# A change to a kernel

A Trainium2 kernel in raw Bass. Each change is traced through the code before it is run; then its result is given, and at the end why.

## The inputs

From the reference program:

~~~python
D_MODEL = 1024
BATCH = 1
SEQ = 256
DEPTH = 2
DEC_BATCH = 1
DEC_SEQ = 256
PAST_LEN = 128
GLA_HEADS = 4
GLA_DK = 64
GLA_DV = 128
GLA_KW = GLA_HEADS * GLA_DK
GLA_WIDTH = GLA_HEADS * GLA_DV
GLA_GATE_RANK = 16
GLA_GATE_TEMP = 16.0
GLA_CHUNK = 64
HY_WIDTH = D_MODEL - GLA_WIDTH
HY_ORDER = 2
HY_DIRS = 2
HY_SHORT = 3
HY_BANDS = 8
HY_EMB = 1 + 2 * HY_BANDS
HY_FFN = 64
HY_N_FILT = HY_ORDER * HY_DIRS * HY_WIDTH
HY_FAST_DECAY = 0.3
HY_SLOW_DECAY = 1.5
HY_DECAY_TARGET = 1e-2
D_FF = -(-8 * D_MODEL // (3 * 256)) * 256
NORM_EPS = 1e-6
IN_SIZES = (GLA_KW, GLA_KW, GLA_WIDTH, GLA_WIDTH, 2 * GLA_GATE_RANK, (HY_ORDER + 1) * HY_WIDTH)
IN_WIDTH = sum(IN_SIZES)
kernel_name = "hybrid_gla_hyena_encoder"
_drawn_inputs = setup_inputs
def setup_inputs(seed: int = 0) -> dict:
    key = jax.random.key(seed)
    keys = jax.random.split(key, 26)
    def nrm(i, shape, scale):
        return scale * jax.random.normal(keys[i], shape, jnp.float32)
    L = DEPTH
    return {
        'x_prompt': nrm(0, (BATCH, SEQ, D_MODEL), 1.0),
        'x_sample': nrm(1, (DEC_BATCH, DEC_SEQ, D_MODEL), 1.0),
        'norm_mix': 1.0 + nrm(2, (L, D_MODEL), 0.02),
        'w_in': nrm(3, (L, D_MODEL, IN_WIDTH), D_MODEL ** -0.5),
        'gla_wg_f': nrm(4, (L, GLA_GATE_RANK, GLA_KW), GLA_GATE_RANK ** -0.5),
        'gla_bg_f': nrm(5, (L, GLA_KW), 0.1),
        'gla_wg_b': nrm(6, (L, GLA_GATE_RANK, GLA_KW), GLA_GATE_RANK ** -0.5),
        'gla_bg_b': nrm(7, (L, GLA_KW), 0.1),
        'gla_norm': 1.0 + nrm(8, (L, GLA_DV), 0.02),
        'hy_conv_w': nrm(9, (L, HY_SHORT, (HY_ORDER + 1) * HY_WIDTH), 0.5),
        'hy_conv_b': nrm(10, (L, (HY_ORDER + 1) * HY_WIDTH), 0.02),
        'hy_w1': nrm(11, (L, HY_EMB, HY_FFN), HY_EMB ** -0.5),
        'hy_b1': nrm(12, (L, HY_FFN), 0.1),
        'hy_freq1': 1.0 + nrm(13, (L, HY_FFN), 0.02),
        'hy_w2': nrm(14, (L, HY_FFN, HY_FFN), HY_FFN ** -0.5),
        'hy_b2': nrm(15, (L, HY_FFN), 0.1),
        'hy_freq2': 1.0 + nrm(16, (L, HY_FFN), 0.02),
        'hy_w3': nrm(17, (L, HY_FFN, HY_N_FILT), 0.01),
        'hy_skip': nrm(18, (L, HY_ORDER, HY_WIDTH), 0.1),
        'hy_norm': 1.0 + nrm(19, (L, HY_WIDTH), 0.02),
        'w_out': nrm(20, (L, D_MODEL, D_MODEL), D_MODEL ** -0.5),
        'norm_ffn': 1.0 + nrm(21, (L, D_MODEL), 0.02),
        'w_gate': nrm(22, (L, D_MODEL, D_FF), D_MODEL ** -0.5),
        'w_up': nrm(23, (L, D_MODEL, D_FF), D_MODEL ** -0.5),
        'w_down': nrm(24, (L, D_FF, D_MODEL), D_FF ** -0.5),
        'norm_final': 1.0 + nrm(25, (D_MODEL,), 0.02),
    }
def setup_inputs(seed=0):
    import zlib
    import numpy as np
    out = dict(_drawn_inputs(seed))
    spreads = {}
    factors = {'gla_bg_f': 3.488,
     'gla_bg_b': 3.5,
     'gla_norm': 5.228,
     'hy_freq1': 3.156,
     'hy_freq2': 2.682,
     'hy_norm': 2.991,
     'norm_ffn': 2.913,
     'norm_final': 2.812}
    for name, (base, spread) in spreads.items():
        noise = np.random.default_rng([zlib.crc32(name.encode()), seed]).standard_normal(out[name].shape)
        drawn = base * np.exp(spread * noise) if base else spread * noise
        out[name] = jnp.asarray(drawn.astype(out[name].dtype))
    for name, factor in factors.items():
        out[name] = (out[name] * factor).astype(out[name].dtype)
    return out
~~~

## The kernel

This version passes the check below. Parts that the changes do not touch are left out, as marked.

~~~python
import math
from contextlib import ExitStack
import numpy as np
import concourse.bass as bass
from concourse import mybir
F32 = mybir.dt.float32
F32R = mybir.dt.float32r
U8 = mybir.dt.uint8
ALU = mybir.AluOpType
ACT = mybir.ActivationFunctionType
P = 128
D_MODEL, SEQ, NSEQ, DEPTH = 1024, 256, 2, 2
TOK = SEQ * NSEQ
HEADS, DK, DV, RANK, TEMP = 4, 64, 128, 16, 16.0
HY, ORDERS = 512, 2
EMB, FFN_HY = 17, 64
D_FF = 2816
EPS = 1e-6
KT = D_MODEL // P
FT = D_FF // P
# ... lines 21 to 25 left out
U_DOWN = U_OUT + KT
UNITS = U_DOWN + FT
# ... lines 28 to 37 left out
OUT_BANKS = ((2, 3), (4, 5), (0, 1), (6, 7))
DOWN_BANKS = ((6, 7), (0, 1), (2, 3), (4, 5))
START_BANKS = ((0, 1), (2, 3), (6, 7), (4, 5))
LEVELS = (128, 64, 32, 16, 8, 4, 2, 1)
MASKED = (16, 8, 4, 2, 1)
BLOCK = 64
NEAR = 2 * MASKED[0]
# ... lines 45 to 47 left out
FACT = 6
# ... lines 49 to 61 left out
C_CW = 0
# ... lines 63 to 73 left out
C_MISC = C_W2 + P
C_W3 = C_MISC + ORDERS * HY
N_PAR = C_W3 + ORDERS * HY
# ... lines 77 to 80 left out
K_WIN = K_INV + 4 * P
N_CST = K_WIN + 2 * HY
COMPS = 4
F_NET1, F_NET2 = 3, 7
F_HALVES = {13 + n: (n // 4, n // 2 % 2, n % 2) for n in range(8)}
SPARE = 5
# ... lines 87 to 89 left out
ITEMS = OPENING + tuple((m, p + d) for p in range(EARLY, FT)
                        for m, d in (("m6", 0), ("m5", 0), ("m7", 0), ("m1", 1), ("m2", 1), ("m4", 0), ("m3", 0))
                        if p + d < FT and (m, p + d) != OPENING[-2])
LAST = FT - 1
CLOSING = (("m6", LAST), ("m3", LAST - 1), ("m7", LAST), ("m5", LAST), ("m4", LAST), ("m3", LAST))
ITEMS = ITEMS[:-len(CLOSING)] + CLOSING
N_ITEMS = len(ITEMS)
NUMBER = {item: j for j, item in enumerate(ITEMS)}
# ... lines 98 to 103 stand in the diff
REST_RANK = [sum(rest_on_vector(i) == rest_on_vector(j) for i in range(j + 1)) for j in range(N_ITEMS)]
N_VECTOR = sum(rest_on_vector(j) for j in range(N_ITEMS))
def raw_room(p):
    return "spec" if p == 1 else "u" if p == 0 or p % 2 else "ring"
# ... lines 108 to 113 left out
def chain_bank(p):
    return (2, 3, 5)[p] if p < 3 else 2 + (p + 1) % 2
def chain_before(p):
    return None if p < 3 else p - 3 if p < 5 else p - 2
def fourth_bank(p):
    return 7 if p and p % 2 == 0 else 4
# ... lines 120 to 132 left out
class Signal:
    def __init__(self, sem, per_layer):
        self.sem, self.per_layer = sem, per_layer
    def at(self, L, n):
        return L * self.per_layer + n
class Steps:
    def __init__(self, sem):
        self.sem, self.n = sem, 0
    def next(self):
        self.n += 1
        return self.n
def build(nc, x_d, units_d, pairs_d, par_d, cst_d, mask_d, gain_d, y_d):
    with ExitStack() as ctx:
        base = (nc.sbuf_base + 63) // 64 * 64
        place = [base]
        def sb(name, cols, dt=F32, at=None):
            size = cols * (1 if dt == U8 else 4)
            off = at
            if at is None:
                off = place[0]
                place[0] += (size + 31) // 32 * 32
            return nc.alloc_sbuf_tensor_at(name, [P, cols], dt, offset=off)
        def sem(name):
            return ctx.enter_context(nc.semaphore(name))
# ... lines 157 to 164 left out
        par = sb("par", N_PAR)
        xs_at = place[0]
        xs = sb("xs", 2 * D_MODEL)[:, :].rearrange("p (r d) -> p r d", r=2)
        gain_at = place[0]
# ... lines 169 to 176 left out
        silu = sb("silu", 3 * SEQ, at=xs_at)[:, :].rearrange("p (r t) -> p r t", r=3)
        u2 = sb("u2", 2 * SEQ, at=xs_at + 12 * SEQ)[:, :].rearrange("p (r t) -> p r t", r=2)
        u3 = sb("u3", 2 * SEQ, at=xs_at + 20 * SEQ)[:, :].rearrange("p (r t) -> p r t", r=2)
# ... lines 180 to 199 left out
        spec = sb("spec", (COMPS + 2) * HY)[:, :].rearrange("p (f c) -> p f c", f=COMPS + 2)
        query_at = place[0]
        query = (sb("query0", TOK)[:, :], sb("query1", TOK, at=gain_at + 4 * SEQ)[:, :])
        sel = sb("sel", 2)
        sign = sb("sign", 1)
        hid_n = sb("hid_n", SEQ, at=spec_at + 16 * HY)
        assert place[0] <= nc.sbuf_usable_end, (place[0], nc.sbuf_usable_end)
        net_at = u_at + 8 * 4 * TOK
        high_at = net_at - 4 * FT * TOK
        assert mix + 4 * FT * TOK <= high_at and high_at == vt_at - 8 * TOK
        hid_rooms = sb("hid", FT * TOK, at=mix)[:, :].rearrange("p (f t) -> p f t", f=FT)
        lo_rooms = sb("hid_lo", FT * TOK, F32R, at=mix)[:, :].rearrange("p (f t) -> p f t", f=FT)
        hi_rooms = sb("hid_hi", FT * TOK, F32R, at=high_at)[:, :].rearrange("p (f t) -> p f t", f=FT)
# ... lines 213 to 221 stand in the diff
        sum_hi, sum_lo = sum_parts[:, 0], sum_parts[:, 1]
        assert vt_at + 96 * SEQ == u_at
        keep = sb("keep", 8 * SEQ, at=u_at + 16 * TOK)[:, :].rearrange("p (k t) -> p k t", k=8)
        s4_raw = keep[:, 4:8]
        raws = {"u": u[:, 0:4], "spec": spec[:, 0:4], "ring": w_raw.rearrange("p r (b c) -> p (r b) c", c=BLOCK_COLS)}
        FIRST, SECOND = slice(0, SEQ), slice(SEQ, TOK)
        factor = {"m1": h_parts[:, :, 0:4, FIRST], "m2": h_parts[:, :, 4:8, FIRST],
                  "m4": h_parts[:, :, 4:8, SECOND], "m7": h_parts[:, :, 0:4, SECOND],
                  "m5": sum_parts[:, :, 0], "m6": sum_parts[:, :, 1], "m3": sum_parts[:, :, 2]}
        def lo_room(f):
            return (f + 14) % FT
        def hi_room(f):
            return 18 + f if f < 4 else f - 2 if f < 20 else f - 20
        ab = [t.rearrange("p (t k) c -> p t k c", t=2) for t in (spec[:, 0:COMPS], u[:, 8:12])]
        arg = sb("arg", SEQ, at=net_at)
        turn = sb("turn", SEQ, at=net_at + 4 * SEQ)
        hid1 = sb("hid1", SEQ, at=net_at + 8 * SEQ)
        hid_a = sb("hid_a", SEQ, at=gain_at)
# ... lines 240 to 257 left out
        win = cst[:, K_WIN:N_CST].rearrange("p (t c) -> p t c", t=2)
        ps = ctx.enter_context(nc.psum_tensor("ps", [P, 8, TOK], F32))
# ... lines 260 to 262 left out
        def item_tile(L, j, part):
            if j < ASIDE_ITEMS:
                room, n = w_aside[:, j // 2, part], j % 2
            else:
                b = PLACE["item", L, j] % BLOCKS
                room, n = (w_hi, w_lo)[part][:, b // 2], b % 2
            return room[:, BLOCK_COLS * n:BLOCK_COLS * n + BLOCK_COLS]
        def item_raw(j):
            m, p = ITEMS[j]
            raw = raws[raw_room(p)]
            if m in SUMS and p >= EARLY:
                return ps[:, {"m5": 0, "m7": 1, "m6": 6, "m4": 0}[m], :]
# ... lines 275 to 289 stand in the diff
            return ps[:, OUT_BANKS[tt][n], :].rearrange("p (k t) -> p k t", k=4)
        def net_bank(L, n):
            return 6 + n if L == 0 else SPARE
# ... lines 293 to 303 left out
        s_sign, s_spread, s_filt = sem("s_sign"), sem("s_spread"), sem("s_filt")
# ... lines 305 to 310 left out
        xsd = Signal(sem("s_xsd"), 2 * TT)
# ... lines 312 to 329 left out
        m1c = Signal(sem("s_m1c"), FT)
        u2c = Signal(sem("s_u2c"), FT)
        u3c = Signal(sem("s_u3c"), FT)
        gate1 = Signal(sem("s_gate1"), FT)
        silu1 = Signal(sem("s_silu1"), WIDE)
        silu2 = Signal(sem("s_silu2"), FT)
        up1 = Signal(sem("s_up1"), FT)
# ... lines 337 to 348 stand in the diff
        sqd = Signal(sem("s_sqd"), 2)
        sqa = Signal(sem("s_sqa"), 2)
# ... lines 351 to 366 left out
        turned = Signal(sem("s_turned"), 2)
        sine = Signal(sem("s_sine"), 2)
# ... lines 369 to 374 stand in the diff
        zp = Signal(sem("s_zp"), 4)
        zabs = Signal(sem("s_zabs"), 4)
# ... lines 377 to 412 left out
        pls = Steps(sem("s_pls"))
# ... lines 414 to 518 left out
        def _(act):
# ... lines 520 to 575 left out
            def x_round_keep(L, tt):
                for n in range(2):
                    bank = ps[:, OUT_BANKS[tt][n], :].rearrange("p (k t) -> p k t", k=4)
# ... lines 579 to 581 left out
            def last_rows_hi(L, tt):
                act.wait_ge(xt.sem, xt.at(2 * L + 1, 2 * tt + 2))
                nc.scalar.activation(h_hi[:, 4:8, tok(tt)], ps[:, OUT_BANKS[tt][1], :].rearrange("p (k t) -> p k t", k=4),
                                     ACT.Copy).then_inc(shi.sem, 1)
            def sum_round(L, dst, src, done):
                act.wait_ge(ssum.sem, ssum.at(L, done))
                nc.scalar.activation(dst, src, ACT.Copy).then_inc(shi.sem, 1)
            def copy_m1(L, p):
                if p >= WIDE:
# ... lines 591 to 598 stand in the diff
                    act.wait_ge(gate1.sem, gate1.at(L, p - 2))
                nc.scalar.activation(m1_of[:, p % 3], chain(p), ACT.Copy).then_inc(m1c.sem, 1)
            def copy_u2(L, p):
                act.wait_ge(prod_done.sem, prod_done.at(L, NUMBER["m6", p] + 1))
                if p >= WIDE:
                    if p == WIDE:
                        act.wait_ge(up2d.sem, up2d.at(L, WIDE))
                    elif p == WIDE + 1:
# ... lines 607 to 613 stand in the diff
                nc.scalar.activation(u2[:, p % 2], chain(p), ACT.Copy).then_inc(u2c.sem, 1)
            def copy_u3(L, p):
# ... lines 616 to 627 stand in the diff
                nc.scalar.activation(u3[:, p % 2], chain(p), ACT.Copy).then_inc(u3c.sem, 1)
            def copy_up(L, p):
                act.wait_ge(s_half[raw_room(p), 0], half_value(L, p))
# ... lines 631 to 633 left out
                else:
                    act.wait_ge(item_lo_v.sem, item_lo_v.at(L, REST_RANK[NUMBER["m7", p - 1]]))
                nc.scalar.activation(ps[:, 1, :], raws[raw_room(p)][:, 1], ACT.Copy).then_inc(upc.sem, 1)
            def silu_first(L, p):
                act.wait_ge(gate1.sem, gate1.at(L, p + 1))
# ... lines 639 to 650 stand in the diff
            def norm_ffn(L):
                b = 2 * L + 1
# ... lines 653 to 702 left out
            def hid_round(L, f):
                if f < 4:
                    act.wait_ge(hid1d.sem, hid1d.at(L, f + 1))
                    act.wait_ge(hid2d.sem, hid2d.at(L, f + 1))
                    act.wait_ge(slo_p.sem, slo_p.at(L, 4))
                else:
                    act.wait_ge(prod_done.sem, prod_done.at(L, N_ITEMS))
                    act.wait_ge(hid2d.sem, hid2d.at(L, FT if f >= 20 else f + 1))
                nc.scalar.activation(hi_rooms[:, hi_room(f)], hid_rooms[:, lo_room(f)], ACT.Copy).then_inc(hhi.sem, 1)
# ... lines 712 to 741 left out
            def round_tile(L, n):
                act.wait_ge(normed.sem, normed.at(L, n + 1))
                dst, src = (mg_hi[:, n], silu_r[:, n]) if n < HEADS else (mh_hi[:, n - HEADS], u[:, 8 + n - HEADS])
# ... lines 745 to 753 stand in the diff
                    if n % COMPS < 2:
                        act.wait_ge(kfp.sem, kfp.at(L, n + 1))
                        nc.scalar.activation(kf[:, n // COMPS, n % 2], ps[:, 6 + n % 2, :], ACT.Copy)\
                            .then_inc(kfc.sem, 1)
            def even_copy(L, n):
                if n % 2 == 0:
                    act.wait_ge(ufp.sem, ufp.at(L, n + 1))
                    nc.scalar.activation(prod, ps[:, 6:8, :], ACT.Copy).then_inc(ecp.sem, 1)
# ... lines 762 to 878 left out
            for L in range(DEPTH):
# ... lines 880 to 967 left out
                for p in range(EARLY, FT):
# ... lines 969 to 999 left out
                    if p + 2 < FT:
                        hi_item(L, NUMBER["m1", p + 2])
# ... lines 1002 to 1005 left out
                        copy_gate(L, p)
                    if p + 2 < FT:
# ... lines 1008 to 1015 stand in the diff
                        hid_round(L, f + 4)
                b, nxt = 2 * L + 2, L * UNITS + UNITS
                if L + 1 < DEPTH:
                    norm(b, nxt)
                else:
# ... lines 1021 to 1025 left out
                    nc.scalar.activation(x[:, TT - 1, half(1)], xs[:, 0, half(1)], ACT.Copy,
                                         scale=rs[:, TT - 1:TT]).then_inc(s_fin, 1)
        @block.gpsimd
        def _(pool):
# ... lines 1030 to 1039 left out
            def sum_rest(L, tt, done, lo, raw, hi, first):
                pool.wait_ge(shi.sem, shi.at(L, done))
                own = slice(P * (tt - 2), P * (tt - 2) + P)
                to = slice(P * (tt - 2 + first), P * (tt - 2 + first) + P)
                nc.gpsimd.tensor_tensor(lo[:, :, to], raw[:, :, own], hi[:, :, to].bitcast(F32),
                                        ALU.subtract).then_inc(slo_p.sem, 1)
            def reduce_rest(L, n, rows, part):
                t, k = arg[0:rows, :], turn[0:rows, :]
                magic = 1.5 * 2.0 ** 23
                if part == 0:
# ... lines 1050 to 1055 left out
                    pool.wait_ge(pls.sem, a)
                for c in (TURN_PARTS[:1], TURN_PARTS[1:2], TURN_PARTS[2:])[part]:
                    a = pls.next()
                    nc.gpsimd.tensor_scalar(hid_b[0:rows, :], k, c, None, ALU.mult).then_inc(pls.sem, 1)
                    pool.wait_ge(pls.sem, a)
                    a = pls.next()
                    nc.gpsimd.tensor_tensor(t, t, hid_b[0:rows, :], ALU.subtract).then_inc(pls.sem, 1)
                    pool.wait_ge(pls.sem, a)
# ... lines 1064 to 1088 stand in the diff
                                        hi_rooms[:, hi_room(f)].bitcast(F32), ALU.subtract).then_inc(hlo.sem, 1)
            def rest_tile(L, n):
                pool.wait_ge(ahi.sem, ahi.at(L, n + 1))
                if n < HEADS:
                    lo, src, hi = mg_lo[:, n], silu_r[:, n], mg_hi[:, n]
                else:
                    lo, src, hi = mh_lo[:, n - HEADS], u[:, 8 + n - HEADS], mh_hi[:, n - HEADS]
                nc.gpsimd.tensor_tensor(lo, src, hi.bitcast(F32), ALU.subtract).then_inc(alo.sem, 1)
# ... lines 1097 to 1121 left out
            for L in range(DEPTH):
# ... lines 1123 to 1150 left out
                lo_item(L, 11)
                sum_rest(L, 2, 9, sum_lo[:, 2], s4_raw, sum_hi[:, 2], 0)
# ... lines 1153 to 1175 stand in the diff
                        hid_rest(L, f + 4)
            pool.wait_ge(s_gain, 16 * (2 * DEPTH + 1))
            pool.wait_ge(xres.sem, xres.at(2 * DEPTH - 1, 2 * TT))
            nc.gpsimd.tensor_tensor(xs[:, 0, half(1)], x[:, TT - 1, half(1)], gain[:, half(1)], ALU.mult).then_inc(s_xg, 1)
        @block.vector
        def _(v):
# ... lines 1182 to 1193 left out
            def x_scale(b, tt):
# ... lines 1195 to 1208 left out
                for n in range(1 if last else 2):
                    to = xs[:, tt % 2, half(n)] if b < 2 * DEPTH else x[:, tt, half(n)]
# ... lines 1211 to 1237 left out
            def outer_sums(L, p):
# ... lines 1239 to 1245 left out
                    v.wait_ge(item_lo_v.sem, item_lo_v.at(L, REST_RANK[NUMBER["m4", p - 1]]))
                v.wait_ge(upc.sem, upc.at(L, p - EARLY + 1))
                a = dve.next()
                nc.vector.tensor_tensor(ps[:, 0, :], ps[:, 1, :], raw[:, 0], ALU.subtract).then_inc(dve.sem, 1)
                v.wait_ge(dve.sem, a)
                nc.vector.tensor_tensor(ps[:, 1, :], raw[:, 2], ps[:, 1, :], ALU.subtract).then_inc(t13.sem, 1)
                nc.vector.tensor_tensor(ps[:, 6, :], raw[:, 2], ps[:, 0, :], ALU.subtract).then_inc(t2.sem, 1)
            def fourth_sum(L, p):
                v.wait_ge(item_lo_v.sem, item_lo_v.at(L, REST_RANK[NUMBER["m5", p]]))
# ... lines 1255 to 1276 stand in the diff
                nc.vector.tensor_tensor(hid_rooms[:, lo_room(p), FIRST], fourth(p), silu[:, p % 3], ALU.mult)\
                    .then_inc(hid1d.sem, 1)
            def hidden_second(L, p):
                v.wait_ge(silu2.sem, silu2.at(L, p + 1))
                v.wait_ge(up2d.sem, up2d.at(L, p + 1))
                nc.vector.tensor_tensor(hid_rooms[:, lo_room(p), SECOND], chain(p), up2[:, p % 2], ALU.mult)\
# ... lines 1283 to 1291 stand in the diff
                v.wait_ge(shi.sem, shi.at(L, 1 if tt == 2 else 3))
                nc.vector.tensor_tensor(s3_raw[:, :, own], keep[:, 0:4, own], rows_of(tt, 0), ALU.subtract).then_inc(ssum.sem, 1)
                v.wait_ge(ssum.sem, ssum.at(L, done + 1))
                nc.vector.tensor_tensor(rows_of(tt, 0), rows_of(tt, 1), s3_raw[:, :, own], ALU.subtract).then_inc(ssum.sem, 1)
            def third_sum(L, tt, done):
                own = slice(P * (tt - 2), P * (tt - 2) + P)
# ... lines 1298 to 1400 left out
            def arg_of(L, n, rows, b, f):
                v.wait_ge(net.sem, net.at(L, n + 1))
                nc.vector.tensor_scalar(arg[0:rows, :], ps[0:rows, SPARE, SECOND], par[0:rows, b:b + 1], par[0:rows, f:f + 1],
                                        ALU.add, ALU.mult).then_inc(argd.sem, 1)
            def hidden_pair(L):
                v.wait_ge(sine.sem, sine.at(L, 2))
                nc.vector.memset(hid_a[FFN_HY:P, 0:1], 0.0).then_inc(hidab.sem, 1)
            def window(L, o, t):
                bank = w3_bank(L, 2 * t)
# ... lines 1410 to 1423 stand in the diff
                    v.wait_ge(zabs.sem, zabs.at(L, h + 1))
                    nc.vector.tensor_scalar(zneg[:, h], ps[:, 2 + h, :], par[:, C_BG + h:C_BG + h + 1], 0.0,
                                            ALU.add, ALU.min).then_inc(zmin.sem, 1)
                nc.vector.memset(bt.rearrange("p h (s t) -> p (h s) t", s=NSEQ)[DK:P, :, 0:1], 0.0)
            def evacuate(L, t):
# ... lines 1429 to 1431 left out
                scale, fwd, bwd = (DK ** -0.5, g2, g1) if kind == "q" else (1.0, g1, g2)
                for n in range(2):
                    h = 2 * i + n
                    rows = slice(DK * n, DK * n + DK)
# ... lines 1436 to 1438 left out
            def gate_sums(L, h):
                v.wait_ge(zln.sem, zln.at(L, h + 1))
                v.wait_ge(zmin.sem, zmin.at(L, h + 1))
                for s in range(NSEQ):
                    cols = slice(SEQ * s, SEQ * s + SEQ)
# ... lines 1444 to 1549 left out
            for L in range(DEPTH):
# ... lines 1551 to 1630 left out
                for p in range(EARLY, FT):
                    up_first(L, p - 1)
                    lo_item(L, NUMBER["m4", p])
                    if L + 1 < DEPTH:
                        if p == F_NET1 + 1:
                            v.wait_ge(s_par, 16 * (L + 2))
                            arg_of(L + 1, 0, FFN_HY, C_B1, C_F1)
                        if p == F_NET2 + 1:
                            arg_of(L + 1, 1, P, C_B2, C_F2)
                        if p == F_NET2 + 5:
                            hidden_pair(L + 1)
                    if p + 1 < FT:
# ... lines 1643 to 1652 stand in the diff
                    if p + 1 < LAST:
                        lo_item(L, NUMBER["m5", p + 1])
                        fourth_sum(L, p + 1)
                        lo_item(L, NUMBER["m7", p + 1])
                    elif p + 1 == LAST:
                        lo_item(L, NUMBER["m7", p + 1])
# ... lines 1659 to 1671 left out
        def _(pe):
            def passes(out, g, k, act_hi, act_lo, start, stop):
                hi, lo = (w_tile(g, part)[:, P * k:P * k + P] for part in range(2))
# ... lines 1675 to 1677 left out
            def rows(banks, g, act_hi, act_lo, start, stop, fresh=False):
                hi, lo = w_tile(g, 0), w_tile(g, 1)
# ... lines 1680 to 1695 left out
            def first_unit(b, g, bank, n, amid=None):
                pe.wait_ge(s_lo, g + 1)
                cols = slice(SEQ * n, SEQ * n + SEQ)
# ... lines 1699 to 1729 left out
            def filters(L, o, t):
                bank = w3_bank(L, 2 * t)
# ... lines 1732 to 1736 left out
                else:
                    pe.wait_ge(hidab.sem, hidab.at(L, 1))
                    pe.wait_ge(s_filt, 16)
                w3 = par[:, C_W3 + o * HY:C_W3 + (o + 1) * HY]
# ... lines 1741 to 1747 stand in the diff
                    pe.wait_ge(abr.sem, abr.at(L, 2 * o + t))
# ... lines 1749 to 1757 stand in the diff
                pe.wait_ge(rest_sem(j).sem, rest_sem(j).at(L, REST_RANK[j]))
                if m == "m1":
                    if p == 0:
                        pe.wait_ge(flo.sem, flo.at(L, 3))
                    elif p >= WIDE + 2:
                        pe.wait_ge(g2c.sem, g2c.at(L, chain_before(p) - WIDE + 1))
# ... lines 1764 to 1801 left out
                elif m == "m5":
# ... lines 1803 to 1806 left out
                    elif fourth_before(p) is not None:
                        pe.wait_ge(hid1d.sem, hid1d.at(L, fourth_before(p) + 1))
                    out, start = fourth(p), True
                else:
                    if p == 0:
                        pe.wait_ge(slo_p.sem, slo_p.at(L, 4))
                    pe.wait_ge(up2d.sem, up2d.at(L, p + 1))
                    out, start = fourth(p), False
# ... lines 1815 to 1830 stand in the diff
                for n in range(a, b):
                    if n % 4 == 0 and L == 0:
# ... lines 1833 to 1840 stand in the diff
                    elif o:
                        pe.wait_ge(kfs.sem, kfs.at(L, o))
                    nc.tensor.matmul(ps[:, 6 + n % 2, :], dft[:, n % 2, e], ab[o][:, e, n % 2], start=True, stop=True)\
                        .then_inc(kfp.sem, 1)
            def low_rank_gates(L):
                for h in range(HEADS):
                    if h == 0:
                        pe.wait_ge(glrt.sem, glrt.at(L, 1))
                    rows = slice(2 * RANK * h, 2 * RANK * h + 2 * RANK)
                    nc.tensor.matmul(ps[:, 2 + h, :], par[rows, C_Z:C_Z + P], glr_t[rows, :],
                                     start=True, stop=True).then_inc(zp.sem, 1)
            def level_step(L, h, p, levels):
# ... lines 1853 to 1868 left out
                if p == 1:
# ... lines 1870 to 1872 left out
                    for n in range(TT):
                        for e in range(0, P, NEAR):
                            cols = slice(P * n + e, P * n + e + NEAR)
# ... lines 1876 to 2028 left out
            for L in range(DEPTH):
# ... lines 2030 to 2087 left out
                product(L, 1)
                x_turn(b, TT - 1)
# ... lines 2090 to 2104 stand in the diff
                    pe.wait_ge(hlo.sem, hlo.at(L, f + 1))
                    for tt in range(TT):
                        if f == 0 and tt == 0 and L + 1 < DEPTH:
                            pe.wait_ge(abr.sem, abr.at(L + 1, 4))
                        if f == 0 and tt == 0:
                            pe.wait_ge(hid2d.sem, hid2d.at(L, FT - 1))
# ... lines 2111 to 2117 left out
                for tt in range(TT):
                    if L + 1 == DEPTH and tt == TT - 1:
                        for n in range(2):
                            out = ps[:, DOWN_BANKS[tt][n], :]
                            for f in range(FT - GROUP, FT):
                                hi, lo = (w_tile(L * UNITS + U_DOWN + f, part)[:, half(n)] for part in range(2))
# ... lines 2124 to 2161 left out
    win = np.exp(-pos[:, None] * deltas).reshape(P, -1)
# ... lines 2163 to 2178 left out
    cols = [np.tile(w_in[:, 1536:1568], (1, 4)) if kind == "glr" else w_in[:, first[kind] + P * i:first[kind] + P * i + P]
            for kind, i in KINDS]
    return np.concatenate([
        tiles(np.concatenate(cols, axis=1)), a["w_out"][L].reshape(KT, P, D_MODEL), a["w_down"][L].reshape(FT, P, D_MODEL),
# ... lines 2183 to 2187 left out
    par = np.zeros((P, N_PAR), np.float32)
# ... lines 2189 to 2203 left out
        rows = slice(FFN_HY * d, FFN_HY * (d + 1))
        par[rows, C_B2] = a["hy_b2"][L]
        par[rows, C_F2] = a["hy_freq2"][L]
# ... lines 2207 to 2235 left out
~~~

## The check

Each version is built for the chip and then run in the instruction-level simulator with its race detector on. The run must end, and the outputs must be finite and agree with the reference within bounds. A version can fail by a data race, a semaphore race, a deadlock, NaN or inf, wrong values, a read of memory that it has not written, or a refusal by the build. The simulator fills memory that was never written with NaN and refuses most reads of bytes that still belong to an earlier tile. The race detector takes semaphore waits and drains, with what follows from them, as order. Queue order serves between TensorE's matmuls and transposes, except in the row-tile case below; on another engine it does not order a compute instruction's write after an earlier compute instruction's read, whatever the distance. It also counts as data races, when nothing orders them, two engines on one PSUM bank and 32-partition quadrant, reads included; two matmuls from different row tiles of one tiling mode into one bank and quadrant; and two Pool instructions in which different Q7 cores both read or both write the same 16 partitions, the cores being counted from each operand's start partition. A wait on an engine's compute instruction covers its earlier compute instructions. Most reads of SBUF or PSUM bytes last written under another tensor's name are refused, padding included.

## Change 1, to the kernel above

~~~diff
--- before.py
+++ after.py
@@ -98,6 +98,8 @@
 ASIDE_ITEMS = 4
 SUMS = ("m5", "m6", "m7", "m4")
 WIDE = 4
+def wide(m, p):
+    return p >= WIDE and m in ("m1", "m6", "m7", "m4")
 def rest_on_vector(j):
     m, p = ITEMS[j]
     return j < ASIDE_ITEMS or (m in SUMS and p >= EARLY)
@@ -213,9 +215,9 @@
         m1_of = sb("m1_of", 3 * SEQ, at=high_at)[:, :].rearrange("p (r t) -> p r t", r=3)
         up2 = sb("up2", 2 * SEQ, at=query_at)[:, :].rearrange("p (r t) -> p r t", r=2)
         m1w = sb("m1w", 2 * TOK, at=high_at)[:, :].rearrange("p (r t) -> p r t", r=2)
-        u2w = sb("u2w", 2 * TOK, at=xs_at + 12 * SEQ)[:, :].rearrange("p (r t) -> p r t", r=2)
-        u3w = (sb("u3w0", TOK, at=gain_at + 8 * SEQ)[:, :], sb("u3w1", TOK, at=query_at)[:, :])
-        hid_m = sb("hid_m", SEQ, at=xs_at + 28 * SEQ)
+        ups = sb("ups", 2 * TOK, at=xs_at + 12 * SEQ)[:, :].rearrange("p (r t) -> p r t", r=2)
+        u3w = sb("u3w", TOK, at=xs_at)[:, :]
+        gates = (sb("gates0", TOK, at=gain_at + 8 * SEQ)[:, :], sb("gates1", TOK, at=query_at)[:, :])
         s_raw_at = mix + 8 * 4 * TOK
         s3_raw = sb("s3_raw", 4 * SEQ, at=s_raw_at)[:, :].rearrange("p (k t) -> p k t", k=4)
         sum_parts = sb("sum_parts", 24 * SEQ, F32R, at=vt_at)[:, :].rearrange("p (v n k t) -> p v n k t", v=2, n=3, k=4)
@@ -275,15 +277,10 @@
             return spec[:, 4 + p] if m == "m6" else raw[:, {"m1": 0, "m2": 3, "m3": 2, "m5": 0, "m7": 1, "m4": 3}[m]]
         def chain(p):
             return ps[:, chain_bank(p), FIRST]
+        def both(p):
+            return ps[:, chain_bank(p), :]
         def direct(p):
-            return ps[:, chain_bank(p), SECOND]
-        def both(m, p):
-            bank = SPARE if m == "m2" else fourth_bank(p) if m in ("m5", "m3") else chain_bank(p)
-            return ps[:, bank, :]
-        def wide_u2(p):
-            return u2w[:, (p + 1) % 2]
-        def wide_gates(p):
-            return spec[:, 4 + p % 2]
+            return ps[:, chain_bank(p), SECOND] if p < WIDE else ps[:, SPARE, FIRST]
         def fourth(p):
             return ps[:, fourth_bank(p), FIRST]
         def rows_of(tt, n):
@@ -337,12 +334,12 @@
         up2d = Signal(sem("s_up2d"), FT)
         hid1d = Signal(sem("s_hid1d"), WIDE)
         hid2d = Signal(sem("s_hid2d"), FT)
-        g1f = Signal(sem("s_g1f"), FT - WIDE)
+        skipd = Signal(sem("s_skipd"), 2)
+        m1f = Signal(sem("s_m1f"), FT - WIDE)
         u2f = Signal(sem("s_u2f"), FT - WIDE)
         u3f = Signal(sem("s_u3f"), FT - WIDE)
         g2c = Signal(sem("s_g2c"), FT - WIDE)
         g2f = Signal(sem("s_g2f"), FT - WIDE)
-        skipd = Signal(sem("s_skipd"), 2)
         wayp = Signal(sem("s_wayp"), 4)
         wayr = Signal(sem("s_wayr"), 4)
         argd = Signal(sem("s_argd"), 2)
@@ -369,6 +366,7 @@
         hidab = Signal(sem("s_hidab"), 1)
         abp = Signal(sem("s_abp"), 4)
         abr = Signal(sem("s_abr"), 4)
+        abw = Signal(sem("s_abw"), 4)
         kfp = Signal(sem("s_kfp"), 8)
         kfc = Signal(sem("s_kfc"), 4)
         kfs = Signal(sem("s_kfs"), 2)
@@ -591,8 +589,8 @@
                     act.wait_ge(prod_done.sem, prod_done.at(L, NUMBER["m1", p] + 1))
                     act.wait_ge(gate1.sem, gate1.at(L, WIDE))
                     if p >= WIDE + 2:
-                        act.wait_ge(g1f.sem, g1f.at(L, p - 2 - WIDE + 1))
-                    nc.scalar.activation(m1w[:, p % 2], both("m1", p), ACT.Copy).then_inc(m1c.sem, 1)
+                        act.wait_ge(g2f.sem, g2f.at(L, p - 2 - WIDE + 1))
+                    nc.scalar.activation(m1w[:, p % 2], both(p), ACT.Copy).then_inc(m1c.sem, 1)
                     return
                 act.wait_ge(prod_done.sem, prod_done.at(L, NUMBER["m2", p] + 1))
                 if p >= 3:
@@ -607,7 +605,7 @@
                         act.wait_ge(up1.sem, up1.at(L, WIDE))
                     else:
                         act.wait_ge(hid2d.sem, hid2d.at(L, p - 1))
-                    nc.scalar.activation(wide_u2(p), both("m6", p), ACT.Copy).then_inc(u2c.sem, 1)
+                    nc.scalar.activation(ups[:, (p + 1) % 2], both(p), ACT.Copy).then_inc(u2c.sem, 1)
                     return
                 if p >= 2:
                     act.wait_ge(up1.sem, up1.at(L, p - 1))
@@ -616,12 +614,10 @@
                 act.wait_ge(prod_done.sem, prod_done.at(L, NUMBER["m7", p] + 1))
                 if p >= WIDE:
                     if p == WIDE:
-                        act.wait_ge(xsd.sem, xsd.at(2 * L + 2, 0))
-                    elif p == WIDE + 1:
-                        act.wait_ge(hid2d.sem, hid2d.at(L, WIDE))
+                        act.wait_ge(hid1d.sem, hid1d.at(L, WIDE))
                     else:
-                        act.wait_ge(u3f.sem, u3f.at(L, p - 2 - WIDE + 1))
-                    nc.scalar.activation(u3w[p % 2], both("m7", p), ACT.Copy).then_inc(u3c.sem, 1)
+                        act.wait_ge(up2d.sem, up2d.at(L, p))
+                    nc.scalar.activation(u3w, both(p), ACT.Copy).then_inc(u3c.sem, 1)
                     return
                 if p >= 2:
                     act.wait_ge(up2d.sem, up2d.at(L, p - 1))
@@ -639,12 +635,12 @@
                 nc.scalar.activation(silu[:, p % 3], silu[:, p % 3], ACT.Silu).then_inc(silu1.sem, 1)
             def copy_gate(L, p):
                 act.wait_ge(prod_done.sem, prod_done.at(L, NUMBER["m4", p] + 1))
-                nc.scalar.activation(wide_gates(p), both("m4", p), ACT.Copy).then_inc(g2c.sem, 1)
+                act.wait_ge(gate1.sem, gate1.at(L, p + 1))
+                nc.scalar.activation(m1w[:, p % 2], both(p), ACT.Copy).then_inc(g2c.sem, 1)
             def silu_both(L, p):
                 act.wait_ge(g2f.sem, g2f.at(L, p - WIDE + 1))
-                act.wait_ge(g1f.sem, g1f.at(L, p - WIDE + 1))
                 act.wait_ge(up1.sem, up1.at(L, p + 1))
-                nc.scalar.activation(both("m3", p), wide_gates(p), ACT.Silu).then_inc(silu2.sem, 1)
+                nc.scalar.activation(ps[:, fourth_bank(p), :], gates[p % 2], ACT.Silu).then_inc(silu2.sem, 1)
             def silu_second(L, p):
                 act.wait_ge(prod_done.sem, prod_done.at(L, NUMBER["m4", p] + 1))
                 nc.scalar.activation(chain(p), chain(p), ACT.Silu).then_inc(silu2.sem, 1)
@@ -745,9 +741,9 @@
                 nc.scalar.activation(dst, src, ACT.Copy).then_inc(ahi.sem, 1)
             def sine_of(L, n, dst, rows):
                 act.wait_ge(turned.sem, turned.at(L, n + 1))
-                if n:
+                if L == 0 and n:
                     act.wait_ge(s_sign, 1)
-                    nc.scalar.activation((hid_m if L else hid_n)[:, :], arg[:, :], ACT.Sin, scale=sign[:, 0:1])
+                    nc.scalar.activation(hid_n[:, :], arg[:, :], ACT.Sin, scale=sign[:, 0:1])
                 nc.scalar.activation(dst[0:rows, :], arg[0:rows, :], ACT.Sin).then_inc(sine.sem, 1)
             def filter_copy(L, a, b):
                 for n in range(a, b):
@@ -1008,8 +1004,8 @@
                         hi_item(L, NUMBER["m2", p + 2])
                     if p < WIDE:
                         silu_second(L, p)
-                    if 13 <= p < 17:
-                        hid_round(L, p - 13)
+                    if p in (11, 13, 15, 17):
+                        hid_round(L, (p - 11) // 2)
                 for f in range(FT - 2):
                     hi_unit(L * UNITS + U_DOWN + f + 2)
                     if f + 4 < FT:
@@ -1064,25 +1060,35 @@
                 if part == 2:
                     nc.gpsimd.tensor_scalar(t, t, PI_BELOW, -PI_BELOW, ALU.min, ALU.max).then_inc(turned.sem, 1)
             def skip_row(L, o):
-                if L == 0:
-                    pool.wait_ge(s_filt, 16)
+                pool.wait_ge(s_filt, 16)
                 pool.wait_ge(abr.sem, abr.at(L, 2 * o + 1))
                 row = ab[o][0:1, 0, 0]
                 nc.gpsimd.tensor_tensor(row, row, par[0:1, C_MISC + o * HY:C_MISC + (o + 1) * HY], ALU.add)\
                     .then_inc(skipd.sem, 1)
-            def folds(L, p):
-                gates, ups, second = wide_gates(p), wide_u2(p), u3w[p % 2]
+            def window_sums(L, o, t):
+                pool.wait_ge(abr.sem, abr.at(L, 2 * o + t + 1))
+                if t == 0:
+                    a = pls.next()
+                    nc.gpsimd.tensor_tensor(spec[0:1, 5], spec[0:1, 5], par[0:1, C_MISC + o * HY:C_MISC + (o + 1) * HY],
+                                            ALU.add).then_inc(pls.sem, 1)
+                    pool.wait_ge(pls.sem, a)
+                nc.gpsimd.tensor_tensor(ab[o][:, t, 0], spec[:, 4], spec[:, 5], ALU.add)
+                nc.gpsimd.tensor_tensor(ab[o][:, t, 1], spec[:, 4], spec[:, 5], ALU.subtract).then_inc(abw.sem, 1)
+            def fold_m1(L, p):
+                pool.wait_ge(m1c.sem, m1c.at(L, p + 1))
+                t = m1w[:, p % 2]
+                nc.gpsimd.tensor_tensor(t[:, FIRST], t[:, FIRST], t[:, SECOND], ALU.add).then_inc(m1f.sem, 1)
+            def fold_u2(L, p):
+                pool.wait_ge(u2c.sem, u2c.at(L, p + 1))
+                t = ups[:, (p + 1) % 2]
+                nc.gpsimd.tensor_tensor(t[:, FIRST], t[:, FIRST], t[:, SECOND], ALU.add).then_inc(u2f.sem, 1)
+            def fold_u3(L, p):
+                pool.wait_ge(u3c.sem, u3c.at(L, p + 1))
+                nc.gpsimd.tensor_tensor(u3w[:, FIRST], u3w[:, FIRST], u3w[:, SECOND], ALU.add).then_inc(u3f.sem, 1)
+            def fold_gate(L, p):
                 pool.wait_ge(g2c.sem, g2c.at(L, p - WIDE + 1))
-                nc.gpsimd.tensor_tensor(gates[:, SECOND], gates[:, FIRST], gates[:, SECOND], ALU.add).then_inc(g2f.sem, 1)
-                pool.wait_ge(gate1.sem, gate1.at(L, p + 1))
-                pool.wait_ge(g2f.sem, g2f.at(L, p - WIDE + 1))
-                nc.gpsimd.tensor_tensor(gates[:, FIRST], m1w[:, p % 2, FIRST], m1w[:, p % 2, SECOND], ALU.add)\
-                    .then_inc(g1f.sem, 1)
-                pool.wait_ge(up1.sem, up1.at(L, p + 1))
-                nc.gpsimd.tensor_tensor(ups[:, FIRST], ups[:, FIRST], ups[:, SECOND], ALU.add).then_inc(u2f.sem, 1)
-                pool.wait_ge(up2d.sem, up2d.at(L, p + 1))
-                pool.wait_ge(u2f.sem, u2f.at(L, p - WIDE + 1))
-                nc.gpsimd.tensor_tensor(ups[:, SECOND], second[:, FIRST], second[:, SECOND], ALU.add).then_inc(u3f.sem, 1)
+                t = m1w[:, p % 2]
+                nc.gpsimd.tensor_tensor(gates[p % 2][:, SECOND], t[:, FIRST], t[:, SECOND], ALU.add).then_inc(g2f.sem, 1)
             def hid_rest(L, f):
                 pool.wait_ge(hhi.sem, hhi.at(L, f + 1))
                 nc.gpsimd.tensor_tensor(lo_rooms[:, lo_room(f)], hid_rooms[:, lo_room(f)],
@@ -1153,23 +1159,33 @@
                 sum_rest(L, 3, 10, sum_lo[:, 2], s4_raw, sum_hi[:, 2], 0)
                 for j in range(12, N_ITEMS):
                     m, p = ITEMS[j]
+                    if m == "m3" and WIDE <= p < LAST:
+                        fold_u2(L, p)
                     if not rest_on_vector(j):
                         lo_item(L, j)
+                    if m == "m3" and WIDE <= p < LAST:
+                        fold_u3(L, p)
+                    if m == "m3" and p in (12, 14, 16, 18):
+                        hid_rest(L, (p - 12) // 2)
+                    if m == "m3" and WIDE <= p + 1 <= LAST:
+                        fold_m1(L, p + 1)
                     if m == "m1" and p - 2 >= WIDE:
-                        folds(L, p - 2)
-                    if m == "m3" and 14 <= p < 18:
-                        hid_rest(L, p - 14)
+                        fold_gate(L, p - 2)
                     if m == "m3" and L + 1 < DEPTH:
                         if F_NET1 < p <= F_NET1 + 3:
                             reduce_rest(L + 1, 0, FFN_HY, p - F_NET1 - 1)
                         if F_NET2 < p <= F_NET2 + 3:
                             reduce_rest(L + 1, 1, P, p - F_NET2 - 1)
-                    if L + 1 < DEPTH and m == "m2" and F_HALVES.get(p - 2, (0, 1, 0))[1:] == (0, 1):
-                        skip_row(L + 1, F_HALVES[p - 2][0])
-                folds(L, LAST - 1)
+                    if L + 1 < DEPTH and m == "m2" and F_HALVES.get(p - 2, (0, 0, 0))[2] and p - 2 < LAST - 1:
+                        window_sums(L + 1, *F_HALVES[p - 2][:2])
+                fold_gate(L, LAST - 1)
+                fold_u2(L, LAST)
                 lo_unit(L * UNITS + U_DOWN)
-                folds(L, LAST)
+                fold_u3(L, LAST)
+                fold_gate(L, LAST)
                 lo_unit(L * UNITS + U_DOWN + 1)
+                if L + 1 < DEPTH:
+                    window_sums(L + 1, 1, 1)
                 for f in range(FT):
                     lo_unit(L * UNITS + U_DOWN + f + 2)
                     if f + 4 < FT:
@@ -1255,22 +1271,33 @@
                 nc.vector.tensor_tensor(ps[:, 0, :], raws[raw_room(p)][:, 3], ps[:, 6, :], ALU.subtract).then_inc(t4.sem, 1)
             def gate_first(L, p):
                 v.wait_ge(prod_done.sem, prod_done.at(L, NUMBER["m2", p] + 1))
+                if p >= WIDE:
+                    v.wait_ge(m1f.sem, m1f.at(L, p - WIDE + 1))
+                    if p >= WIDE + 2:
+                        v.wait_ge(silu2.sem, silu2.at(L, p - 1))
+                    nc.vector.tensor_tensor(gates[p % 2][:, FIRST], direct(p), m1w[:, p % 2, FIRST], ALU.add)\
+                        .then_inc(gate1.sem, 1)
+                    return
                 v.wait_ge(m1c.sem, m1c.at(L, p + 1))
-                to, part, m1 = (silu[:, p % 3], direct(p), m1_of[:, p % 3]) if p < WIDE else \
-                    (m1w[:, p % 2], both("m2", p), m1w[:, p % 2])
-                nc.vector.tensor_tensor(to, part, m1, ALU.add).then_inc(gate1.sem, 1)
+                nc.vector.tensor_tensor(silu[:, p % 3], direct(p), m1_of[:, p % 3], ALU.add).then_inc(gate1.sem, 1)
             def up_second(L, p):
                 v.wait_ge(prod_done.sem, prod_done.at(L, NUMBER["m5", p] + 1))
+                if p >= WIDE:
+                    v.wait_ge(u2f.sem, u2f.at(L, p - WIDE + 1))
+                    v.wait_ge(u3f.sem, u3f.at(L, p - WIDE + 1))
+                    nc.vector.tensor_tensor(ups[:, (p + 1) % 2, SECOND], fourth(p), u3w[:, FIRST], ALU.add)\
+                        .then_inc(up2d.sem, 1)
+                    return
                 v.wait_ge(u3c.sem, u3c.at(L, p + 1))
-                to, part, u3_of = (up2[:, p % 2], fourth(p), u3[:, p % 2]) if p < WIDE else \
-                    (u3w[p % 2], both("m5", p), u3w[p % 2])
-                nc.vector.tensor_tensor(to, part, u3_of, ALU.add).then_inc(up2d.sem, 1)
+                nc.vector.tensor_tensor(up2[:, p % 2], fourth(p), u3[:, p % 2], ALU.add).then_inc(up2d.sem, 1)
             def up_first(L, p):
                 v.wait_ge(prod_done.sem, prod_done.at(L, NUMBER["m3", p] + 1))
+                if p >= WIDE:
+                    v.wait_ge(u2f.sem, u2f.at(L, p - WIDE + 1))
+                    to = ups[:, (p + 1) % 2, FIRST]
+                    nc.vector.tensor_tensor(to, fourth(p), to, ALU.add).then_inc(up1.sem, 1)
+                    return
                 v.wait_ge(u2c.sem, u2c.at(L, p + 1))
-                if p >= WIDE:
-                    nc.vector.tensor_tensor(wide_u2(p), both("m3", p), wide_u2(p), ALU.add).then_inc(up1.sem, 1)
-                    return
                 nc.vector.tensor_tensor(fourth(p), fourth(p), u2[:, p % 2], ALU.add).then_inc(up1.sem, 1)
                 v.wait_ge(silu1.sem, silu1.at(L, p + 1))
                 v.wait_ge(up1.sem, up1.at(L, p + 1))
@@ -1283,9 +1310,10 @@
                     .then_inc(hid2d.sem, 1)
             def hidden_both(L, p):
                 v.wait_ge(silu2.sem, silu2.at(L, p + 1))
-                v.wait_ge(u2f.sem, u2f.at(L, p - WIDE + 1))
-                v.wait_ge(u3f.sem, u3f.at(L, p - WIDE + 1))
-                nc.vector.tensor_tensor(hid_rooms[:, lo_room(p)], both("m3", p), wide_u2(p), ALU.mult).then_inc(hid2d.sem, 1)
+                v.wait_ge(up1.sem, up1.at(L, p + 1))
+                v.wait_ge(up2d.sem, up2d.at(L, p + 1))
+                nc.vector.tensor_tensor(hid_rooms[:, lo_room(p)], ps[:, fourth_bank(p), :], ups[:, (p + 1) % 2], ALU.mult)\
+                    .then_inc(hid2d.sem, 1)
             def first_sums(L, tt):
                 b, own, done = 2 * L + 1, slice(P * (tt - 2), P * (tt - 2) + P), 2 * (tt - 2)
                 v.wait_ge(xt.sem, xt.at(b, 2 * tt + 2))
@@ -1410,14 +1438,16 @@
                 v.wait_ge(abp.sem, abp.at(L, 2 * o + t + 1))
                 nc.vector.tensor_tensor(ab[o][:, t], ps[:, bank:bank + 2, :],
                                         win[:, t].unsqueeze(1).to_broadcast([P, 2, HY]), ALU.mult).then_inc(abr.sem, 1)
-            def window_half(L, o, t, n):
+            def window_half(L, p, o, t, n):
                 if n == 0:
                     v.wait_ge(wayp.sem, wayp.at(L - 1, 2 * o + t + 1))
+                    if t or o:
+                        v.wait_ge(abw.sem, abw.at(L - 1, 2 * o + t))
                 else:
                     v.wait_ge(abp.sem, abp.at(L, 2 * o + t + 1))
                 cols = slice(SEQ * n, SEQ * n + SEQ)
-                nc.vector.tensor_tensor(ab[o][:, t, :, cols], ps[:, SPARE, :].rearrange("p (e c) -> p e c", e=2),
-                                        win[:, t, cols].unsqueeze(1).to_broadcast([P, 2, SEQ]), ALU.mult)\
+                nc.vector.tensor_tensor(spec[:, 4, cols], ps[:, SPARE, SECOND], win[:, t, cols], ALU.mult)
+                nc.vector.tensor_tensor(spec[:, 5, cols], ps[:, fourth_bank(p), SECOND], win[:, t, cols], ALU.mult)\
                     .then_inc(abr.sem if n else wayr.sem, 1)
             def gate_parts(L):
                 for h in range(HEADS):
@@ -1643,10 +1673,10 @@
                         outer_sums(L, p + 1)
                     if WIDE < p < LAST:
                         hidden_both(L, p - 1)
-                    if L + 1 < DEPTH and p in F_HALVES:
-                        window_half(L + 1, *F_HALVES[p])
                     if p + 1 < FT:
                         lo_item(L, NUMBER["m6", p + 1])
+                    if L + 1 < DEPTH and p in F_HALVES:
+                        window_half(L + 1, p, *F_HALVES[p])
                     up_second(L, p)
                     if p == LAST:
                         hidden_both(L, p - 1)
@@ -1741,7 +1771,7 @@
                 nc.tensor.matmul(ps[:, bank, :], hid_a[:, t:SEQ:2], w3, start=True, stop=True)
                 last = nc.tensor.matmul(ps[:, bank + 1, :], hid_n[:, t:SEQ:2], w3, start=True, stop=True)
                 last.then_inc(abp.sem, 1)
-            def filter_half(L, o, t, n):
+            def filter_half(L, p, o, t, n):
                 if n:
                     pe.wait_ge(wayr.sem, wayr.at(L - 1, 2 * o + t + 1))
                 elif o or t:
@@ -1749,9 +1779,11 @@
                 else:
                     pe.wait_ge(hidab.sem, hidab.at(L, 1))
                 at = C_W3 + o * HY + SEQ * n
-                for cols, signed in ((FIRST, hid_a), (SECOND, hid_m)):
-                    last = nc.tensor.matmul(ps[:, SPARE, cols], signed[:, t:SEQ:2], par[:, at:at + SEQ], start=True,
-                                            stop=True)
+                outs = (ps[:, SPARE, SECOND], ps[:, fourth_bank(p), SECOND])
+                for way in range(2):
+                    rows = slice(FFN_HY * way, FFN_HY * way + FFN_HY)
+                    last = nc.tensor.matmul(outs[way], hid_a[rows, t:SEQ:2], par[rows, at:at + SEQ], start=False,
+                                            stop=True, skip_group_check=True)
                 last.then_inc(abp.sem if n else wayp.sem, 1)
             def product(L, j):
                 m, p = ITEMS[j]
@@ -1815,16 +1847,15 @@
                 hi, lo = item_tile(L, j, 0), item_tile(L, j, 1)
                 for k in range(KT // 2):
                     cols = slice(P * k, P * k + P)
-                    if p >= WIDE:
-                        nc.tensor.matmul(both(m, p).rearrange("p (v t) -> p v t", v=2), hi[:, cols], factor[m][:, :, k],
+                    if wide(m, p):
+                        nc.tensor.matmul(both(p).rearrange("p (v t) -> p v t", v=2), hi[:, cols], factor[m][:, :, k],
                                          start=start and k == 0, stop=False, skip_group_check=True)
                     else:
                         nc.tensor.matmul(out, hi[:, cols], factor[m][:, 0, k], start=start and k == 0, stop=False,
                                          skip_group_check=True)
                         nc.tensor.matmul(out, hi[:, cols], factor[m][:, 1, k], start=False, stop=False,
                                          skip_group_check=True)
-                    last = nc.tensor.matmul(both(m, p)[:, FIRST] if p >= WIDE else out, lo[:, cols], factor[m][:, 0, k],
-                                            start=False, stop=k == KT // 2 - 1,
+                    last = nc.tensor.matmul(out, lo[:, cols], factor[m][:, 0, k], start=False, stop=k == KT // 2 - 1,
                                             skip_group_check=True)
                 last.then_inc(prod_done.sem, 1)
             def filter_spectra(L, a, b):
@@ -1833,8 +1864,7 @@
                         pe.wait_ge(abr.sem, abr.at(L, 2 + n // 2))
                         pe.wait_ge(skipd.sem, skipd.at(L, 1 + n // 4))
                     if n % 4 == 0 and L:
-                        pe.wait_ge(abr.sem, abr.at(L, 4))
-                        pe.wait_ge(skipd.sem, skipd.at(L, 2))
+                        pe.wait_ge(abw.sem, abw.at(L - 1, 4))
                     o, e = n // COMPS, n % COMPS // 2
                     if e:
                         pe.wait_ge(kfc.sem, kfc.at(L, 2 * o + n % 2 + 1))
@@ -2090,15 +2120,15 @@
                 for j in range(2, N_ITEMS):
                     product(L, j)
                     m, p = ITEMS[j]
-                    if L + 1 < DEPTH and m == "m6":
-                        if p in (F_NET1 + 1, F_NET2 + 1) or p in F_HALVES:
-                            pe.wait_ge(gate1.sem, gate1.at(L, p + 1))
+                    if L + 1 < DEPTH and m == "m6" and p in (F_NET1 + 1, F_NET2 + 1):
+                        pe.wait_ge(gate1.sem, gate1.at(L, p + 1))
                         if p == F_NET1 + 1:
                             net_one(L + 1)
-                        if p == F_NET2 + 1:
+                        else:
                             net_two(L + 1)
-                        if p in F_HALVES:
-                            filter_half(L + 1, *F_HALVES[p])
+                    if L + 1 < DEPTH and m == "m5" and p in F_HALVES:
+                        pe.wait_ge(gate1.sem, gate1.at(L, p + 1))
+                        filter_half(L + 1, p, *F_HALVES[p])
                 b = 2 * L + 2
                 for f in range(FT - GROUP):
                     g = L * UNITS + U_DOWN + f
~~~

### Trace

1. Hunks in order.
- `wide(m, p)`: m1, m6, m7, m4 at p ≥ 4 stay two-halved; m2, m5, m3 become one-half.
- SBUF: `ups` at xs_at+12·SEQ (16·SEQ bytes), `u3w` at xs_at (8·SEQ), `gates` at gain_at+8·SEQ and query_at; `hid_m`, `u2w` and the old pair go.
- PSUM helpers: `both(p)` is the chain bank; `direct(p)` is bank 5 FIRST when wide.
- Semaphores: `g1f` becomes `m1f`; `abw` is new, 4 per layer.
- Scalar: waits and targets of the four copies, `silu_both`, `sine_of`, `hid_round` at p = 11, 13, 15, 17.
- Pool: `folds` split into four; `window_sums` added; `hid_rest` at 12, 14, 16, 18.
- Vector: `gate_first`, `up_second`, `up_first`, `hidden_both`, `window_half` (into spec[4], spec[5]).
- PE: `filter_half` with 64-row operands and start=False, moved after m5; the m/lo passes; `filter_spectra` waits `abw`.

2. Overlays. `silu` is bytes 0..12·SEQ of xs, u2 12..20, u3 20..28. `ups` is 12..28 and `u3w` 0..8. xs is 2·1024·4 = 32·SEQ bytes, so both fit. `copy_u2(4)` takes slot (4+1)%2 = 1, bytes 20..28, over u3, and waits `up2d` 4, u3's readers. `copy_u2(5)` takes slot 0 over u2 and waits `up1` 4. p = 6 waits `hid2d` 5, which is `hidden_both(4)`, reader of slot 1. `copy_u3(4)` lands on silu rows 0 and 1 and waits `hid1d` 4, after the last `silu` read. Later trips wait `up2d.at(L, p)`, the read of `u3w` in `up_second(p-1)`. Closed.

3. gates. Does `gate_first(5)` overwrite up2 (query_at) too early? up2 row 0 is read by `hidden_second(2)` on the same engine, where queue order alone is no order. `outer_sums` holds `v.wait_ge(dve.sem, a)` before each later trip, and that wait covers earlier Vector instructions. Row 1 is overwritten by `fold_gate(5)`, behind g2c, behind `copy_gate(5)`, behind gate1 6. gates0 sits where u3w0 sat. The gain DMA's guard is among left-out lines. For reuse, `gate_first(p)` waits `silu2.at(L, p - 1)`, i.e. `silu_both(p-2)`. `fold_gate` inherits it through gate1. Closed as far as printed.

4. m1w. `copy_m1(p)` writes both halves, `fold_m1` adds SECOND into FIRST, `gate_first` reads FIRST after `m1f`, `copy_gate` rewrites after gate1 p+1, `fold_gate` sums into gates SECOND, `copy_m1(p+2)` waits g2f p−3. Each link has a wait. `silu_both` does not name gate1, but g2f implies it through g2c.

5. ups values. `fold_u2` makes FIRST the sum; `up_second` waits u2f before overwriting SECOND with m5 + u3w FIRST; `up_first` adds the fourth bank to FIRST. `hidden_both` waits both and multiplies the two halves by silu in the fourth bank. This equals the old arrangement: FIRST with m3, SECOND with m5. The m2 value is now two passes in FIRST, so SECOND needs no fold. Consistent.

6. Counts on Pool. `fold_m1` runs at m3 with p = 3..20, giving 4..21: 18. `fold_u2`/`fold_u3`: 4..20, then LAST: 18. `fold_gate`: m1 6..21 gives 4..19, then 20 and 21: 18. `hid_rest`: 0..3, each one item after its `hid_round` (11 then 12). `window_sums`: m2 16, 18, 20 for halves 14, 16, 18, then the explicit (1,1): 4. Matches `abw`.

7. Written bits under start=False. `filter_half` writes bank 5 SECOND and fourth bank SECOND. The Trainium skill's PSUM page says a first_mm clears the whole 2 KiB bank's bits on the quadrants written, and a matmul without it overwrites where the bit is clear. m5(p) has `out, start = fourth(p), True` and now writes FIRST only; the filter follows it at once, so SECOND is clear. Bank 5: m2's start line is left out. In the passing code m2 alone fills bank 5 at each wide p with no other clear most trips, so its start must be true; now it sets only FIRST. m3 then accumulates in FIRST, its bits intact since the filter does not clear.

8. Row tiles. Way 0 uses rows 0..63 into bank 5, way 1 rows 64..127 into bank 4 or 7: different banks, so the row tiles of the two ways do not meet in a bank. Operands start at partitions 0 and 64, both legal; M is 128 and the output 256 columns.

9. Bank conflicts. Bank 5's earlier reader is `gate_first(p)`; PE waits gate1 p+1. The fourth bank's reader `up_second(p)` comes behind `window_half(p)`, which waits wayp or abp, so behind the filter. m3(p) waits up2d p+1, behind `window_half`. `silu_both` writes that bank after up1 p+1. For m2(p+1) in bank 5 the guard against `window_half(p)` lies in left-out lines. The old filter filled the same bank, and the old `window_half` signalled the same wayr/abr. At the tail, the down pass waits abr 4, covering bank 7 at p = 20.

10. Filter values. Old: the e=1 part came from sign-scaled rows, a difference of the two halves. New: spec[4] ± spec[5]. Skip now enters spec[5] row 0, adding to the sum and subtracting from the difference at position 0. Does that spoil e=1? The old hid_n was not zeroed at position 0 while hid_a was (`memset(hid_a[FFN_HY:P, 0:1])`), so the sine weight there has to be zero. The constant `sign` is built in left-out lines; forward-first with + is what the row order `FFN_HY * d` suggests.

11. spec[4], spec[5]. They were the old wide gates, which moved out. hid_n lies in spec[4] but is written only at L = 0. `window_half` n=0 of the next pair waits abw of the previous; n=1 writes other columns. `window_sums` waits abr, and that wait covers the earlier Vector writes. The skip add is followed by a pls wait. All Pool operands start at partition 0.

12. Deadlock at p = 15: `window_half` waits abw 1, from Pool after m2(16)'s rest. Pool's earlier work there includes fold_u2/u3(14), fold_m1(15), fold_gate(14), all fed by items before the filter of 15; `hi_item(m2, 16)` is issued in Scalar's trip 14. The vector chain reaches trip 15 without it. p = 19 with abw 3 is the same shape. `window_half` now stands after `lo_item(m6, p+1)`, while m2(p+1) may wait for it. With four or more ring blocks, m6(p+1)'s slot is freed by m1(p+1) or earlier, before m2(p+1). The ring size and Scalar's order are left out; raw uses four blocks at least.

13. Closing. Pool: fold_gate(20), fold_u2(21), lo_unit, fold_u3(21). up_second(21) waits u3f behind lo_unit of U_DOWN, whose slots come from closing items before m3(21). Closed, the old `folds(LAST)` having needed up1 of LAST after the same lo_unit.

14. Weighing. No printed line gives a fault. Remaining risks are unseen: Scalar's order for m6(p+1) against the later `window_half` (a hang), the sign convention, and the gain DMA guard. The riskiest new access is the start=False write into the fourth bank's SECOND half, closed by `out, start = fourth(p), True` on m5 just before it. The forecast is a pass.

Verdict before the run: it passes the check (chance of passing: 70 in 100).

### Result

The version passed the check.

## Why change 1 passed

A near version deadlocked:

~~~text
DeadlockException: Deadlock detected!
simulate(): machine quiescent with 63 timeline(s) still parked — deadlock:
  core 0 I-12214: parked on SemWait { wait: SyncWait { sync_type: semaphore, id: 196, ant_name: Some("s_abw"), wait_mode: sem_ge_imm, wait_value: Some(4), wait_reg: None }, receive_overhead_ns: 29 }
  core 0 I-2412: parked on SemWait { wait: SyncWait { sync_type: semaphore, id: 197, ant_name: Some("s_kfp"), wait_mode: sem_ge_imm, wait_value: Some(9), wait_reg: None }, rec
~~~

From that version to this one:

~~~diff
--- before.py
+++ after.py
@@ -1177,5 +1177,5 @@
                         if F_NET2 < p <= F_NET2 + 3:
                             reduce_rest(L + 1, 1, P, p - F_NET2 - 1)
-                    if L + 1 < DEPTH and m == "m2" and F_HALVES.get(p - 2, (0, 0, 0))[2]:
+                    if L + 1 < DEPTH and m == "m2" and F_HALVES.get(p - 2, (0, 0, 0))[2] and p - 2 < LAST - 1:
                         window_sums(L + 1, *F_HALVES[p - 2][:2])
                 fold_gate(L, LAST - 1)
@@ -1185,4 +1185,6 @@
                 fold_gate(L, LAST)
                 lo_unit(L * UNITS + U_DOWN + 1)
+                if L + 1 < DEPTH:
+                    window_sums(L + 1, 1, 1)
                 for f in range(FT):
                     lo_unit(L * UNITS + U_DOWN + f + 2)
~~~

The place most easily broken is the count of `abw`. `filter_spectra` waits `abw.at(L - 1, 4)`, which for L = 1 is 4, so all four `window_sums` calls must be emitted.

`F_HALVES` maps 13 + n, so its second halves fall at p = 14, 16, 18 and 20. The loop call places each sum at the m2 item whose p is two higher: m2 of 16, 18, 20 and 22. FT is 22, so the last p is 21 and m2 of 22 does not exist.

The near version had only that loop call, so (1, 1) was never emitted and `abw` stopped at 3. Its message fits: I-12214 is parked on `s_abw` ≥ 4. I-2412 is parked on `s_kfp` ≥ 9, the first increment of layer 1 (8 per layer), which comes from the matmul behind that wait, so it is a consequence.

The line that holds is `window_sums(L + 1, 1, 1)` after the second `lo_unit`. The added `p - 2 < LAST - 1` is inert, since p − 2 is at most 19 for m2 and at even half-ends never passes 18.

The rule, that a wait needs enough emitted increments, comes from the code and the message.

The trace in hindsight. The forecast was right. Step 6 decided it: it counts the `window_sums` calls at m2 16, 18 and 20 plus the explicit (1, 1), four in all, which is the count the near version missed. Step 14 named the `start=False` write as riskiest instead; step 7 closes that with m5's printed start, though m2's start was inferred.

No step's conclusion is false. Two wordings are loose: step 5's two passes leave out the `lo` matmul, which also lands in FIRST, and step 6's "one item after" is one p later, which is several items. Steps 3, 9, 10, 12 and 13 lean on left-out lines or a guess: the gain guard, m2's bank guard, the sign constant, ring size and closing slots. The simulator pass settles those doubts for the simulator; nothing was run on a chip.

To carry over. When a producer call is moved into a loop at a lag (here m2 with p two above the half's), list the trips that the loop really has and count the calls against the consumer's wait; the last one may need to be emitted after the loop.
